# A change to a kernel

A Trainium2 kernel in raw Bass. Each change is traced through the code before it is run; then its result is given, and at the end why.

## The inputs

From the reference program:

~~~python
D_MODEL = 2048
BATCH = 1
SEQ = 256
DEPTH = 1
N_META = 16
GRID_W = 64
Q_BLOCK = 128
HEAD_DIM = 128
MIX_WIDTH = D_MODEL
A_WIDTH = MIX_WIDTH // 2
A_HEADS = A_WIDTH // HEAD_DIM
A_KV_HEADS = 2
A_GROUP = A_HEADS // A_KV_HEADS
B_WIDTH = MIX_WIDTH - A_WIDTH
B_V_DIM = HEAD_DIM
B_QK_DIM = HEAD_DIM // 2
B_HEADS = B_WIDTH // B_V_DIM
ROPE_THETA = 10000.0
NORM_EPS = 1e-6
A_Q_COLS = A_HEADS * HEAD_DIM
A_KV_COLS = A_KV_HEADS * HEAD_DIM
A_GATE_COLS = A_WIDTH
B_QK_COLS = B_HEADS * 2 * B_QK_DIM
B_V_COLS = B_HEADS * B_V_DIM
B_GATE_COLS = B_WIDTH
IN_PROJ_SIZES = (A_Q_COLS, A_KV_COLS, A_KV_COLS, A_GATE_COLS,
                 B_QK_COLS, B_QK_COLS, B_V_COLS, B_GATE_COLS)
IN_PROJ_WIDTH = sum(IN_PROJ_SIZES)
SPLIT_POINTS = tuple(int(c) for c in np.cumsum(IN_PROJ_SIZES)[:-1])
CHUNK = 64
LEFT_CHUNKS = 8
BAND = LEFT_CHUNKS + 1
N_HEADS = 16
HEAD_DIM_2 = 64
ATTN_WIDTH = N_HEADS * HEAD_DIM_2
MAX_REL = 128
POOL_WINDOWS = (2, 4, 8, 16)
EPS = 1e-6
def setup_inputs(seed=0):
    out = dict(first_inputs(seed))
    for name, value in second_inputs(seed + 1).items():
        if name != "x":
            out[name + "_2"] = value
    return out
def setup_inputs(seed=0):
    import zlib
    import numpy as np
    out = dict(_drawn_inputs(seed))
    spreads = {}
    factors = {'q_norm_g': 8.0,
     'k_norm_g': 8.0,
     'lambda_q1': 2.761,
     'lambda_k2': 8.0,
     'subln_g': 3.221,
     'post_norm_g': 3.805,
     'norm_mix_2': 7.481,
     'rel_bias_2': 30.648,
     'pool_scale_2': 8.0,
     'norm_ffn_2': 21.121,
     'norm_final_2': 7.42}
    for name, (base, spread) in spreads.items():
        noise = np.random.default_rng([zlib.crc32(name.encode()), seed]).standard_normal(out[name].shape)
        drawn = base * np.exp(spread * noise) if base else spread * noise
        out[name] = __import__('jax').numpy.asarray(drawn.astype(out[name].dtype))
    for name, factor in factors.items():
        out[name] = (out[name] * factor).astype(out[name].dtype)
    return out
~~~

## The kernel

This version passes the check below. Parts that the changes do not touch are left out, as marked.

~~~python
import numpy as np
import concourse.bass as bass
from concourse import mybir
from concourse.alu_op_type import AluOpType as ALU
F32 = mybir.dt.float32
F32R = mybir.dt.float32r
ACT = mybir.ActivationFunctionType
AX = mybir.AxisListType.X
P = 128
D = 2048
KT = D // P
TOK = 256
TT = TOK // P
# ... lines 14 to 32 left out
Q_WOUT = len(W1)
Q_W2 = Q_WOUT + 4
# ... lines 35 to 39 left out
PAIR_LOADS = (("L", 0), ("R", 0), ("L", 1), ("L", 2), ("L", 3), ("R", 1), ("R", 2), ("R", 3))
PAIR_LAST = ("v4", "c", ("L", 3), ("L", 5), ("L", 7), ("R", 3), ("R", 5), ("R", 7))
PAIR_TURN = (Q_MIX, Q_MIX + 4, Q_WO2, Q_WO2 + 2)
BRANCH_TURN = (Q_MIX + 2, Q_MIX + 3, Q_MIX + 6, Q_MIX + 7)
def pair_home(op):
    if op in ("a", "v1", "v2", "v4"):
        return 0, 0
    if op == "b":
        return 0, 1
    if op == "v3":
        return 1, 0
    if op == "c":
        return 1, 1
    return PAIR_LOADS.index((op[0], op[1] // 2)), op[1] % 2
def entry(kind, n, ops, p):
    order = []
    for op, own in zip(ops, ("a", "v1", "v2", "b")):
        order += [(kind, n, op), ("pair", p, own)]
    return order + [("pair", p, op) for op in ("v3", "c", "v4")]
def plain(p, side, first=2, last=8):
    return [("pair", p, (side, n)) for n in range(first, last)]
def branch(c, last=8):
    return [("branch", c, j) for j in range(last)]
FLAT = entry("gate", 11, (4, 5, 6, 7), 0) + plain(0, "L") + plain(0, "R") + branch(0) + branch(1, 4)
# ... lines 64 to 76 stand in the diff
    return 8 * q + (MORE if q >= Q_W2 else 0)
def w_done(p, op):
    return W_PLACE[p, op] + 1
B_FLAT = first_of(Q_MIX) - 4
PLACE = {key: B_FLAT + n for n, key in enumerate(FLAT)}
B_FF = B_FLAT + len(FLAT)
LOAD_ORDER = (("gate", 11), ("pair", 0), ("branch", 0), ("branch", 1), ("pair", 1), ("branch", 2), ("branch", 3), ("pair", 2), ("pair", 3))
def done_of(kind, n, op):
    return PLACE[kind, n, op] + 1
def unit_done(kind, n, m):
    if kind == "pair":
        return done_of(kind, n, PAIR_LAST[m])
    if kind == "gate" and m < 2:
        return first_of(Q_MIX - 1) + 2 * m + 2
    return done_of(kind, n, 2 * m + 1)
def slot_free(kind, n, m):
    if m >= 4:
        return unit_done(kind, n, m - 4)
    before = LOAD_ORDER[LOAD_ORDER.index((kind, n)) - 1]
    return unit_done(*before, m + 4 if before[0] == "pair" else m)
ORDER = (("a", 0), ("b", 0), ("g", 0), ("c", 0), ("v1", 0), ("g", 1), ("v2", 0), ("u", 0), ("v3", 0),
         ("a", 1), ("b", 1), ("v4", 0), ("c", 1), ("u", 1), ("v1", 1), ("v2", 1), ("v3", 1),
         ("a", 2), ("v4", 1), ("b", 2), ("c", 2), ("v1", 2), ("v2", 2), ("v3", 2), ("v4", 2))
# ... lines 100 to 107 left out
AT = {op: x for x, op in enumerate(ORDER)}
# ... lines 109 to 112 left out
def home_of(op):
    kind, n = op
    if kind in ("a", "v1"):
        return "gate", 1 + n, 0
    if kind in ("b", "v4"):
        return "gate", 1 + n, 1
    if kind == "v3":
        return "up", 1 + n, 0
    if kind in ("c", "v2"):
        return "up", 1 + n, 1
    return {"g": "gate", "u": "up", "d": "down"}[kind], n // 2, n % 2
def last_use(what, r):
    return max(x for x, op in enumerate(ORDER) if home_of(op)[:2] == (what, r))
# ... lines 126 to 128 left out
BANKS = {"a": ("q1",), "b": ("q2",), "c": ("q3",), "v1": ("q5",), "v2": ("q6",), "v3": ("q7",), "v4": ("q4",),
# ... lines 130 to 137 left out
TURNED = {key: n + 1 for n, key in enumerate(TURNED_ORDER)}
# ... lines 139 to 141 left out
def use_of(b, half=0):
    if b < Q_WOUT:
        return 0 if b == 0 else 2 * b - 1 + half if b <= 6 else 6 + b
    if b < Q_W2:
        return U_WOUT + b - Q_WOUT
    c = b - Q_W2
    return 23 if c == 0 else 22 + 2 * c + half if c < 5 else 32 if c == 5 else 21 + 2 * c + half if c < 8 else 29 + c
BACK = {key: n for n, key in enumerate((b, half) for b in (3, 4, 5) for half in range(2))}
EVICTED = {b: n + 1 for n, b in enumerate((7, 8, 9, 10, 11, 12) + tuple(Q_W2 + c for c in (0, 5)))}
# ... lines 151 to 164 left out
G_X, G_Y, G_H1, G_POOL, G_ATT, G_MERGED, G_H2, G_FF = 0, 8, 16, 24, 28, 32, 40, 48
LATE = {26: G_POOL, 27: G_POOL + 2}
LATE[Q_FF] = G_H2 + 6
LATE_BEFORE = {("pair", 1, ("L", 3)): G_MERGED, ("pair", 1, ("L", 6)): G_MERGED + 2, ("branch", 3, 2): G_MERGED + 4,
               ("pair", 2, ("L", 3)): G_MERGED + 6, ("pair", 3, ("L", 3)): G_H2, ("pair", 3, ("L", 6)): G_H2 + 2,
               ("pair", 3, ("R", 6)): G_H2 + 4}
STAT_AFTER = {("pair", 0, ("L", 4)): G_ATT, ("pair", 0, ("L", 7)): G_ATT + 2,
              ("pair", 1, ("L", 6)): G_MERGED, ("pair", 1, ("R", 3)): G_MERGED + 2, ("branch", 3, 4): G_MERGED + 4,
              ("pair", 2, ("L", 6)): G_MERGED + 6, ("pair", 3, ("L", 6)): G_H2, ("pair", 3, ("R", 3)): G_H2 + 2,
              ("pair", 3, ("R", 7)): G_H2 + 4}
# ... lines 175 to 183 left out
        self.engine, self.sem, self.n = engine, sem, 0
# ... lines 185 to 190 left out
def build(nc, t, out):
    from contextlib import ExitStack
    ctx = ExitStack()
    with ctx:
# ... lines 195 to 259 left out
        v2 = place("v2", [P, TT, 1024], at=o_r + 16384)
# ... lines 261 to 286 left out
        wraw = place("wraw", [P, 4, 2, P], at=o_1 + 20992)
        wshi = place("wshi", [P, 4, 2, P], F32R, at=o_1 + 25088)
        wslo = place("wslo", [P, 4, 2, P], F32R, at=o_1 + 29184)
# ... lines 290 to 358 left out
        hi_ready, lo_ready, piece_used = sem("hi_ready"), sem("lo_ready"), sem("piece_used")
# ... lines 360 to 374 left out
        evicted = sem("evicted")
# ... lines 376 to 382 left out
        ysq, post_scaled, yvar, yrstd, h1_ready, h1sq, h1var, h1rstd = (
            sem("ysq"), sem("post_scaled"), sem("yvar"), sem("yrstd"), sem("h1_ready"), sem("h1sq"), sem("h1var"),
# ... lines 385 to 394 left out
        ws_raw, ws_hi, ws_ready = sem("ws_raw"), sem("ws_hi"), sem("ws_ready")
# ... lines 396 to 408 left out
        use = {}
        def block_taken(b, half=1):
            return (evicted, EVICTED[b]) if b in EVICTED else (turned, TURNED[b, half])
        def use_taken(n):
            if n < U_MIX:
                blocks = [(b, h) for b in range(Q_MIX) for h in range(2) if use_of(b, h) == n]
                b, half = blocks[-1]
                if Q_WOUT <= b < Q_W2:
                    return post_scaled, b - Q_WOUT + 1
# ... lines 418 to 451 left out
        def stat_home(s):
            if s < G_Y:
                return xhi[:, 2 * s:2 * s + 2, 0:TOK], xlo[:, 2 * s:2 * s + 2, 0:TOK], 2 * s
            if s < G_H1:
                k = 2 * (s - G_Y)
# ... lines 457 to 482 left out
        def y_squares(act, b, tiles=range(TT)):
            c = b - Q_WOUT
            for i in tiles:
                if c == 3 and i == 0:
                    act.wait_ge(y_tile0, 1)
                else:
                    act.wait_ge(piece_used, w_done(c // 2, ("LR"[c % 2], 7)))
                if c or i:
                    act.wait_ge(ysq, TT * c + i)
                nc.scalar.activation(tmp[:, 0, :], acc[use_of(b) % 2][i][:], ACT.Square, accum_out=ssy[:, i, c:c + 1]).then_inc(ysq, 1)
        def evict2(act, prev, banks, pieces):
# ... lines 494 to 496 left out
            for i in range(TT):
                done = nc.scalar.activation(v2[:, i, prev // 5 * CW:(prev // 5 + 1) * CW], banks[i][:], ACT.Copy, scale=r2[:, i:i + 1])
            done.then_inc(evicted, 1)
# ... lines 500 to 542 left out
        def _(pe):
# ... lines 544 to 554 left out
            def pieces_by_tile(banks, stat, slots, kt0):
                for i in range(TT):
                    for n, slot in enumerate(slots):
# ... lines 558 to 613 left out
            def back_to_rows(b, half):
# ... lines 615 to 618 left out
                if (b, half) != (KVA, 0):
                    for at, tiles in ((0, KEY_TILES[0:2]), (1, KEY_TILES[2:3])):
                        if at:
                            bank = aux_bank()
                        for i, (k0, rows) in enumerate(tiles):
# ... lines 624 to 653 left out
            def tile_squares(bank, i):
                for n, kt in enumerate((0, 1, 8, 9)):
# ... lines 656 to 713 left out
            def transpose_probs(n):
                pe.wait_ge(*((exped, n + 1) if is_a(n) else (probs, n + 1 if is_b(n) else n - 7)))
                if n < ITEMS1:
                    for i in range(1 if is_b(n) else 2):
                        bank = aux_bank()
                        p = pslot(n)[:, i, :]
                        for k, (k0, rows) in enumerate(KEY_TILES):
# ... lines 721 to 730 left out
            def attend(n):
# ... lines 732 to 737 left out
                if n < ITEMS1:
# ... lines 739 to 741 left out
                    for i in range(1 if is_b(n) else 2):
                        o, w = bank[:, i * HD:(i + 1) * HD], pt[:, i, :]
                        for k, (_, rows) in enumerate(KEY_TILES):
                            done = nc.tensor.matmul(o, w[0:rows, k * P:(k + 1) * P], v[0:rows, k, c], start=k == 0, stop=k == 2)
                else:
                    pair_of = (n - ITEMS1) // 2
                    for k in range(2):
                        for h in range(2):
                            v = v2[:, k, P * pair_of + 64 * h:P * pair_of + 64 * h + 64]
# ... lines 751 to 779 left out
            for b in range(Q_WOUT):
                for j in range(8):
                    g = 8 * b + j
                    attention(g)
                    if b == Q_WOUT - 1 and j in (1, 2, 6):
                        k = (1, 2, 6).index(j)
                        pe.wait_ge(gated, (1, 1, 2)[k])
                        transpose_group(G_Y + k, ybuf, 2 * k)
# ... lines 788 to 831 left out
            def y_group(s):
                pe.wait_ge(gated, (s - G_Y) // 2 + 1)
                transpose_group(s, ybuf, 2 * (s - G_Y))
# ... lines 835 to 847 left out
            def pair_product(g, op, left, right, stat, hi, lo):
                if op == "a":
                    pair_part(g, left[0], stat, 0, start=True)
                elif op == "b":
                    pair_part(g, left[0], tiles_from(stat, 2), 0)
                elif op == "c":
                    pair_part(g, right[0], sum_of(hi, lo, 3), 0)
                elif op == "v1":
                    pair_part(g, sbank[0], sum_of(hi, lo, 0), 0, start=True)
                elif op == "v2":
                    pair_part(g, left[1], sum_of(hi, lo, 1), 0)
                elif op == "v3":
                    pair_part(g, left[1], sum_of(hi, lo, 2), 0)
                elif op == "v4":
                    pair_part(g, left[1], tiles_from(stat, 2), 1)
                else:
                    banks = left if op[0] == "L" else right
                    pair_part(g, banks[0], tiles_from(stat, 2 * op[1]), 0, last=False)
                    pair_part(g, banks[1], tiles_from(stat, 2 * op[1]), 1)
# ... lines 867 to 874 stand in the diff
                    if p == 0:
                        pe.wait_ge(stat_ready, G_Y + 2)
                if op == "v1":
                    if p == 0:
                        pe.wait_ge(attended, ITEMS1)
                        pe.wait_ge(ws_ready, 1)
                    else:
                        pe.wait_ge(w_kept, p)
                if op == "v2":
                    pe.wait_ge(w_seeded, p + 1)
                if op == "v3":
                    pe.wait_ge(w_corrected, 2 * p + 1)
                if op == "c":
                    pe.wait_ge(w_right, p + 1)
                if op == "v4":
                    pe.wait_ge(w_corrected, 2 * p + 2)
                if p == 0 and op[0] == "L":
                    pe.wait_ge(stat_ready, G_Y + op[1] + 1)
                if (p, op) == (1, ("R", 6)):
# ... lines 894 to 897 left out
                pair_product(g, op, left, right, y_stat, wshi, wslo)
# ... lines 899 to 960 left out
            for kind, n, op in FLAT:
# ... lines 962 to 975 left out
                if kind == "pair":
# ... lines 977 to 981 left out
                    if op == "v1":
# ... lines 983 to 989 left out
                    if op == "v2":
                        pe.wait_ge(seeded, n + 1)
                    if op == "v3":
# ... lines 993 to 995 left out
                    if op == "v4":
                        pe.wait_ge(corrected, 2 * n + 2)
                    if n == 2 and op in (("L", 2), ("L", 4), ("L", 6)):
# ... lines 999 to 1056 left out
            def body(i, odd):
                first, last = isinstance(i, int) and i == 0, isinstance(i, int) and i == FF_BODIES - 1
                for x, (kind, n) in enumerate(ORDER):
# ... lines 1060 to 1077 left out
                    if x == AT["v3", 0]:
# ... lines 1079 to 1098 left out
                    if kind == "v1":
                        into(x, odd, qbank["q5"], s_stat(0), 2 * n, 0)
                    if kind == "v2":
                        into(x, odd, qbank["q6"], s_stat(1), 2 * n, 0)
                    if kind == "v3":
                        into(x, odd, qbank["q7"], s_stat(2), 2 * n, 0)
                    if kind == "v4":
# ... lines 1106 to 1150 left out
        def _(sp):
            def rows(ap, n):
                return bass.AP(tensor=ap.tensor, offset=0, ap=[[0, P], [1, n]])
            def quad(q, srcs, base=None):
                for u in range(4):
                    if q == Q_W2:
                        sp.wait_ge(lo_ready, w_done(1, PAIR_LAST[u + 4]))
# ... lines 1158 to 1198 left out
            for n, name in enumerate(("lambda_q1", "lambda_k1", "lambda_q2", "lambda_k2")):
                sp.dma_start(lamt[:, n, :], rows(t[name], 64)).then_inc(lam_in, 16)
            for q in range(2, Q_WOUT):
# ... lines 1202 to 1208 left out
            for p in range(2):
                sides = {"L": column_block(t["w_out"][0], 2 * p * CW), "R": column_block(t["w_out"][0], (2 * p + 1) * CW)}
                for m, (side, r) in enumerate(PAIR_LOADS):
                    if m >= 4:
                        sp.wait_ge(lo_ready, w_done(p, PAIR_LAST[m - 4]))
                    else:
                        sp.wait_ge(lo_ready, w_done(0, PAIR_LAST[m + 4]) if p else 8 * (Q_WOUT - 1) + 2 * m + 2)
                    sp.dma_start(raw[:, m % 4], sides[side][r].rearrange("(k p) n -> p k n", p=P)).then_inc(raw_in[m % 4], 16)
            for c in range(12):
# ... lines 1218 to 1221 left out
                if c == 1:
                    sp.wait_ge(stat_ready, G_Y + 8)
                    sp.dma_start(invc[:], t["invc_t"]).then_inc(poolw_in, 16)
                    sp.dma_start(poolw[:], t["pool_w_2"][0].rearrange("g (k p) e -> p (g k) e", p=P)).then_inc(poolw_in, 16)
            def pair_loads(p, w, c0):
                sides = {"L": column_block(w, c0), "R": column_block(w, c0 + CW)}
                for m, (side, r) in enumerate(PAIR_LOADS):
                    sp.wait_ge(lo_ready, slot_free("pair", p, m))
                    sp.dma_start(raw[:, m % 4], sides[side][r].rearrange("(k p) n -> p k n", p=P)).then_inc(raw_in[m % 4], 16)
            for p in range(2):
                pair_loads(p, w2, (12 + 2 * p) * CW)
                for c in (2 * p, 2 * p + 1):
                    for u, src in enumerate(branch_block((t["w_branch_a_2"][0], t["w_branch_b_2"][0]), c * CW)):
# ... lines 1235 to 1265 left out
            for m, u in enumerate(TAIL_UNITS):
# ... lines 1267 to 1279 left out
        def _(act):
# ... lines 1281 to 1297 left out
            def stat_group(s):
                hi, _, g = stat_home(s)
                if G_ATT <= s < G_MERGED:
                    act.wait_ge(attended, ITEMS1 + 2 * (s - G_ATT + 1))
                    nc.scalar.activation(hi, yt[:, 2 * (s - G_ATT):2 * (s - G_ATT) + 2, :], ACT.Copy).then_inc(stat_hi, 1)
                    return
                if s < G_Y:
                    act.wait_ge(x_in[s], 16)
                    for k in range(2):
                        done = nc.scalar.activation(hi[:, k, :], xt[:, 2 * s + k, :], ACT.Copy, scale=gcol[:, g + k:g + k + 1])
                    done.then_inc(stat_hi, 1)
                    return
                act.wait_ge(aux_ready, use["stat", s])
                bank = aux[(use["stat", s] - 1) % 2]
                if g is None:
                    nc.scalar.activation(hi, bank[:], ACT.Copy).then_inc(stat_hi, 1)
                else:
                    if s >= G_H2:
                        for k in range(2):
                            nc.scalar.activation(rows_of[:, g - 32 + k, :], bank[:, k * TOK:(k + 1) * TOK], ACT.Copy, scale=gcol[:, g + k:g + k + 1])
                    nc.scalar.activation(hi[:, 0, :], bank[:, 0:TOK], ACT.Copy, scale=gcol[:, g:g + 1])
                    nc.scalar.activation(hi[:, 1, :], bank[:, TOK:CW], ACT.Copy, scale=gcol[:, g + 1:g + 2]).then_inc(stat_hi, 1)
# ... lines 1320 to 1357 left out
            stat_group(G_X)
# ... lines 1359 to 1361 left out
            def block1_side(b, j):
                prev = b - 1
                if j == 2 and prev in EVICTED:
# ... lines 1365 to 1376 left out
                    done.then_inc(evicted, 1)
# ... lines 1378 to 1405 left out
            def block1_rope(b, j):
# ... lines 1407 to 1413 left out
                if W1[prev][0] == "qa" and j in (3, 4, 5, 6):
                    act.wait_ge(evicted, EVICTED[prev])
# ... lines 1416 to 1429 left out
            for b in range(Q_WOUT):
                for j in range(8):
                    if b == Q_WOUT - 1 and j in (4, 5):
                        stat_group(G_Y + j - 4)
                    split(b, j)
                    attention_early(8 * b + j)
                    if b == 0 and j == 0:
                        stat_group(G_X + 1)
                    if b == 0 and 1 <= j < 7:
                        stat_group(G_X + j + 1)
# ... lines 1440 to 1454 left out
                    if b:
# ... lines 1456 to 1460 left out
                        if b == 11 and j == 5:
                            act.wait_ge(evicted, EVICTED[10])
                            for k, gate in enumerate((tmp, stg)):
# ... lines 1464 to 1466 left out
            def w_hi(p, op):
                g = W_PLACE[p, op]
                m, half = pair_home(op)
                if op in ("a", "c") or half == 0 and m > 1:
                    act.wait_ge(raw_in[m % 4], 16 * (Q_WOUT + 2 * p + m // 4 + 1))
                if op in ("v1", "v2", "v3", "v4"):
                    act.wait_ge(w_sums, 4 * p + {"v1": 1, "v3": 2, "v2": 3, "v4": 4}[op])
                act.wait_ge(piece_used, g - 3)
                nc.scalar.activation(whi[:, g % 4], pair_raw(op), ACT.Copy).then_inc(hi_ready, 1)
            def w_seed_left(p):
                act.wait_ge(piece_used, w_done(p, "a"))
                left = acc[use_of(Q_WOUT + 2 * p) % 2]
                nc.scalar.activation(left[1], left[0], ACT.Copy).then_inc(w_seeded, 1)
            def w_keep(p):
                act.wait_ge(piece_used, w_done(p, "v1"))
                if p:
                    act.wait_ge(w_corrected, 2 * p)
                nc.scalar.activation(q5[:], sbank[0][:], ACT.Copy).then_inc(w_kept, 1)
# ... lines 1485 to 1514 stand in the diff
                if (p, op) == (0, ("R", 4)):
                    y_squares(act, Q_WOUT)
                if (p, op) == (1, ("R", 4)):
                    y_squares(act, Q_WOUT + 2)
            for c in range(12):
                b = Q_W2 + c
                for j in range(4 if c == 11 else 8):
                    if c == 0 and j == 2:
                        y_squares(act, b - 1, (0,))
                        h1_hi(0, 0)
                        h1_hi(0, 1)
                        y_squares(act, b - 1, (1,))
                        h1_hi(0, 2)
                        h1_hi(0, 3)
                    split(b, j)
                    attention_early(8 * b + j)
# ... lines 1531 to 1533 left out
                    if c == 1 and j == 0:
                        stat_group(G_H1 + 7)
                    if c == 0 and j > 2:
                        stat_group(G_H1 + j - 1)
# ... lines 1538 to 1553 left out
                    if b - 1 in EVICTED and j == 2:
# ... lines 1555 to 1560 left out
                    if b in LATE and j == 6:
                        stat_group(LATE[b])
                        stat_group(LATE[b] + 1)
# ... lines 1564 to 1580 left out
            def flat_hi(kind, n, op):
# ... lines 1582 to 1593 left out
                if op in ("v1", "v2", "v3", "v4"):
                    act.wait_ge(pair_sums, 4 * n + {"v1": 1, "v3": 2, "v2": 3, "v4": 4}[op])
# ... lines 1596 to 1601 left out
            def keep_q5(p):
                act.wait_ge(piece_used, done_of("pair", p, "v1"))
# ... lines 1604 to 1616 left out
            for kind, n, op in FLAT:
                flat_hi(kind, n, op)
                if kind == "pair" and op == "v4":
# ... lines 1620 to 1624 left out
                if before[1] == ("pair", "v1"):
                    seed_left(before[0])
                if before[1] == ("pair", "v2"):
                    keep_q5(before[0])
                before = [n, (kind, op)]
                if kind == "pair" and n < 2 and op == ("R", 4):
# ... lines 1631 to 1636 left out
                if (kind, n, op) in STAT_AFTER:
                    stat_group(STAT_AFTER[kind, n, op])
                    stat_group(STAT_AFTER[kind, n, op] + 1)
                if (kind, n, op) == ("pair", 3, ("R", 2)):
                    h2_squares(0)
                if (kind, n, op) == ("pair", 3, ("R", 5)):
# ... lines 1643 to 1647 left out
            for c in range(2):
                q = Q_FF + c
                for j in range(8):
# ... lines 1651 to 1653 left out
                    if q in LATE and j == 6:
                        stat_group(LATE[q])
                        stat_group(LATE[q] + 1)
# ... lines 1657 to 1672 left out
            def hi_part(i, odd, x):
# ... lines 1674 to 1678 left out
                if op[0] in ("v1", "v2", "v3", "v4"):
                    act.wait_ge(sums_made, 12 * i + 4 * op[1] + {"v1": 1, "v3": 2, "v2": 3, "v4": 4}[op[0]])
# ... lines 1681 to 1734 left out
            for i in range(TT):
# ... lines 1736 to 1743 left out
                for n, c in enumerate(OUT_S[i]):
# ... lines 1745 to 1749 left out
        def _(dve):
            chain = Chain(dve, dve_steps)
            def split(q, j, base=None):
                g = (first_of(q) if base is None else base) + j
                if isinstance(g, int) and g < 3:
                    for k, (half_hi, half_lo) in enumerate(((first_hi, first_lo), (hi_ready, lo_ready))):
                        dve.wait_ge(half_hi, j + 1)
                        nc.vector.tensor_tensor(wlo[:, j, k], raw[:, j // 2, 2 * (j % 2) + k], whi[:, j, k].bitcast(F32),
                                                ALU.subtract).then_inc(half_lo, 1)
                    return
                dve.wait_ge(hi_ready, g + 1)
                nc.vector.tensor_tensor(wlo[:, g % 4], raw[:, j // 2, 2 * (j % 2):2 * (j % 2) + 2, :],
                                        whi[:, g % 4].bitcast(F32), ALU.subtract).then_inc(lo_ready, 1)
            def stat_group(s):
                hi, lo, g = stat_home(s)
                dve.wait_ge(stat_hi, s + 1)
                if G_ATT <= s < G_MERGED:
                    nc.vector.tensor_tensor(lo, yt[:, 2 * (s - G_ATT):2 * (s - G_ATT) + 2, :], hi.bitcast(F32), ALU.subtract).then_inc(stat_ready, 1)
                    return
                if s < G_Y:
                    for k in range(2):
                        done = nc.vector.scalar_tensor_tensor(lo[:, k, :], xt[:, 2 * s + k, :], gcol[:, g + k:g + k + 1],
                                                              hi[:, k, :].bitcast(F32), ALU.mult, ALU.subtract)
                    done.then_inc(stat_ready, 1)
                    return
                bank = aux[(use["stat", s] - 1) % 2]
                if g is None:
                    nc.vector.tensor_tensor(lo, bank[:], hi.bitcast(F32), ALU.subtract).then_inc(stat_ready, 1)
                else:
                    nc.vector.scalar_tensor_tensor(lo[:, 0, :], bank[:, 0:TOK], gcol[:, g:g + 1], hi[:, 0, :].bitcast(F32),
                                                   ALU.mult, ALU.subtract)
                    nc.vector.scalar_tensor_tensor(lo[:, 1, :], bank[:, TOK:CW], gcol[:, g + 1:g + 2], hi[:, 1, :].bitcast(F32),
                                                   ALU.mult, ALU.subtract).then_inc(stat_ready, 1)
# ... lines 1783 to 1815 left out
            def part2(n):
# ... lines 1817 to 1820 left out
                if is_b(n):
# ... lines 1822 to 1827 left out
                    nc.vector.scalar_tensor_tensor(p[:, 0, :], p[:, 0, :], rs[:, 0:1], p[:, 1, :],
                                                   ALU.mult, ALU.subtract).then_inc(probs, 1)
# ... lines 1830 to 1874 left out
            stat_group(G_X)
            def meta_parts():
# ... lines 1877 to 1881 left out
                nc.vector.tensor_tensor(xlo[:, :, TOK:KEYS], mtmp[:], xhi[:, :, TOK:KEYS].bitcast(F32),
                                        ALU.subtract).then_inc(meta_stat, 1)
            def times_gate(k):
# ... lines 1885 to 1887 left out
                else:
                    dve.wait_ge(evicted, EVICTED[9 + k])
# ... lines 1890 to 1925 left out
                    dst = turn[n % 2][:]
                else:
                    h = 4 * part + 2 * half
                    dst = ktb[:, h:h + 2, :]
                take_turned(pieces, [(dst[:, c, :], acc[use_of(block, half) % 2][c][:, 0:KEYS]) for c in range(2)], rbc[:])
            def sums_of_rows(rows_, hi, lo, dst):
                chain.after(chain.step(nc.vector.tensor_tensor(rows_[:], hi[:, 0:4, 0:TOK].bitcast(F32), lo[:, 0:4, 0:TOK].bitcast(F32), ALU.add)))
                a11, a21 = (rows_[:, 0:2, i * P:(i + 1) * P] for i in range(TT))
                a12, a22 = (rows_[:, 2:4, i * P:(i + 1) * P] for i in range(TT))
                s1, s2, s3, s4 = (dst[:, k] for k in range(4))
                chain.after(chain.step(nc.vector.tensor_tensor(s1, a21, a22, ALU.subtract)))
                chain.step(nc.vector.tensor_tensor(s3, a11, a21, ALU.subtract))
                chain.after(chain.step(nc.vector.tensor_tensor(s2, s1, a11, ALU.subtract)))
                return nc.vector.tensor_tensor(s4, a12, s2, ALU.add)
            for b in range(Q_WOUT):
                for j in range(8):
                    if b == Q_WOUT - 1 and j in (4, 5):
# ... lines 1943 to 1949 stand in the diff
                    if b == 0 and j == 0:
                        stat_group(G_X + 1)
                    if b == 0 and 1 <= j < 7:
                        stat_group(G_X + j + 1)
                    if b == 0 and j == 7:
                        meta_parts()
                    turned1(b, j)
                    if b == 3 and j == 5:
                        dve.wait_ge(lam_in, 64)
                        for k in range(2):
                            done = nc.vector.tensor_tensor_reduce(junk[:, 64 * k:64 * k + 64], lamt[:, 2 * k, :], lamt[:, 2 * k + 1, :], 1.0, 0.0,
                                                                  ALU.mult, ALU.add, lsum[:, k:k + 1])
                            if k == 0:
                                s = chain.step(done)
                        done.then_inc(lam_sums, 1)
                    if b == 3 and j == 7:
                        dve.wait_ge(consts_in, 80)
# ... lines 1967 to 1991 left out
                    if b == 4 and j == 1:
                        dve.wait_ge(lam_exp, 1)
                        chain.after(chain.step(nc.vector.tensor_tensor(lam, lsum[:, 0:1], lsum[:, 1:2], ALU.subtract)))
                        nc.vector.tensor_scalar(lam, lam, LAMBDA_INIT, None, ALU.add).then_inc(lam_ready, 1)
                    attention(8 * b + j)
                    if (b, j) in GATE_STEPS:
                        times_gate(GATE_STEPS.index((b, j)))
            def h1_lo(i, kt):
                dve.wait_ge(*h1_part_done(i, kt, h1_first_hi, stat_hi))
                bank = sbank[kt // 2] if kt % 2 else aux[(use["h1", i, kt // 2] - 1) % 2]
                part = slice(i * P, (i + 1) * P)
                nc.vector.scalar_tensor_tensor(hlo[:, kt, part], bank[:, 0:P], gcol[:, 16 + kt:17 + kt],
                                               hhi[:, kt, part].bitcast(F32), ALU.mult, ALU.subtract).then_inc(h1_part_ready(i, kt)[0], 1)
            def post_scale_tile(i):
                cs = slice(3 * CW, 4 * CW)
                dve.wait_ge(ysq, 7 + i)
                done = nc.vector.tensor_tensor(ybuf[:, i, cs], acc[use_of(Q_WOUT + 3) % 2][i][:], grow[:, cs], ALU.mult)
                if i:
                    done.then_inc(post_scaled, 1)
            def post_scale(b):
                c = b - Q_WOUT
                if c == 0:
# ... lines 2014 to 2021 stand in the diff
                dve.wait_ge(sq, n)
                chain.after(chain.step(nc.vector.reduce_sum(dst, src, AX)))
                nc.vector.tensor_scalar(dst, dst, 1.0 / D, EPS, ALU.mult, ALU.add).then_inc(sem_out, 1)
            def w_lo(p, op):
                g = W_PLACE[p, op]
                dve.wait_ge(hi_ready, g + 1)
                nc.vector.tensor_tensor(wlo[:, g % 4], pair_raw(op), whi[:, g % 4].bitcast(F32), ALU.subtract).then_inc(lo_ready, 1)
            def w_sum(kind, p):
                b11, b21, b12, b22 = (raw[:, m, 2 * half:2 * half + 2, :] for m in range(2) for half in range(2))
                if kind == "v1":
                    dve.wait_ge(raw_in[1], 16 * (Q_WOUT + 2 * p + 1))
                    nc.vector.tensor_tensor(b11, b11, b12, ALU.add).then_inc(w_sums, 1)
                if kind == "v3":
                    nc.vector.tensor_tensor(b12, b12, b22, ALU.add).then_inc(w_sums, 1)
                if kind == "v2":
                    dve.wait_ge(w_sums, 4 * p + 1)
                    nc.vector.tensor_tensor(b11, b11, b22, ALU.add).then_inc(w_sums, 1)
                if kind == "v4":
                    dve.wait_ge(w_sums, 4 * p + 3)
                    nc.vector.tensor_tensor(b11, b11, b21, ALU.add).then_inc(w_sums, 1)
            def w_without_u2(p):
                dve.wait_ge(piece_used, w_done(p, "v2"))
                dve.wait_ge(w_kept, p + 1)
                if p:
                    dve.wait_ge(w_right, p)
                nc.vector.tensor_tensor(less_u2[:], q5[:], acc[use_of(Q_WOUT + 2 * p) % 2][1], ALU.subtract).then_inc(w_corrected, 1)
            def w_without_u3(p):
                dve.wait_ge(piece_used, w_done(p, "v3"))
# ... lines 2050 to 2065 stand in the diff
                if op == "v2":
# ... lines 2067 to 2078 stand in the diff
                    stat_group(G_Y + 6)
# ... lines 2080 to 2089 stand in the diff
                cs = slice(c0, c1)
                for i in tiles:
                    x = xres[:, i, cs]
                    nc.vector.scalar_tensor_tensor(x, ybuf[:, i, cs], rp[:, i:i + 1], x, ALU.mult, ALU.add).then_inc(h1_ready, 1)
            def home2(c):
                h = W2[c] % 2 * 4
                dst, scale = ((q2t, SCALE_B), (k2t, 1.0), None, (ut, 1.0))[W2[c] // 2]
                return dst[:, h:h + 4, :], scale
            def summed2(c, j):
                if j == 6 and Q_W2 + c in SUMMED:
                    take_sum(Q_W2 + c, 0, first_of(Q_W2 + c) + 4, home2(c)[0][:, 0:2, :])
                if j == 2 and Q_W2 + c - 1 in SUMMED:
                    take_sum(Q_W2 + c - 1, 1, first_of(Q_W2 + c), home2(c - 1)[0][:, 2:4, :])
                if j == 3 and Q_W2 + c - 1 in SUMMED:
                    dst, scale = home2(c - 1)
                    take_scaled(Q_W2 + c - 1, dst, rbc2[:], scale)
            for c in range(12):
                b = Q_W2 + c
                for j in range(4 if c == 11 else 8):
                    if c == 0 and j == 2:
                        dve.wait_ge(post_scaled, 3)
                        dve.wait_ge(xres_in, 16)
                        total(ssy[:, 0, :], rp[:, 0:1], yvar, ysq, 7)
# ... lines 2113 to 2119 left out
                        total(ssy[:, 1, :], rp[:, 1:2], yvar, ysq, 8)
# ... lines 2121 to 2129 left out
                    if c == 0 and j == 3:
                        stat_group(G_H1 + 2)
# ... lines 2132 to 2136 left out
                    if c == 0 and j > 2:
                        stat_group(G_H1 + j)
# ... lines 2139 to 2152 left out
                    if c == 11 and j == 3:
                        dve.wait_ge(hs_hi, 1)
                        nc.vector.tensor_tensor(hslo[:], hraw[:], hshi[:].bitcast(F32), ALU.subtract).then_inc(hs_ready, 1)
                    if b in LATE and j == 6:
                        stat_group(LATE[b])
                        stat_group(LATE[b] + 1)
# ... lines 2159 to 2170 left out
            def ff_stat(i, buf):
                for k in range(2):
                    dve.wait_ge(stat_hi, G_FF + 2 * i + k + 1)
                    nc.vector.tensor_tensor(flo[buf][:, 2 * k:2 * k + 2, :], ff_bank[k][:],
                                            fhi[buf][:, 2 * k:2 * k + 2, :].bitcast(F32), ALU.subtract).then_inc(stat_ready, 1)
# ... lines 2176 to 2179 left out
            def flat_lo(kind, n, op):
# ... lines 2181 to 2183 left out
                nc.vector.tensor_tensor(wlo[:, g % 4], source, whi[:, g % 4].bitcast(F32), ALU.subtract).then_inc(lo_ready, 1)
            def pair_sum(kind, when, p):
                b11, b21, b12, b22 = (raw[:, m, 2 * half:2 * half + 2, :] for m in range(2) for half in range(2))
                if kind == "v1":
                    dve.wait_ge(raw_in[1], 16 * (when + 1))
                    nc.vector.tensor_tensor(b11, b11, b12, ALU.add).then_inc(pair_sums, 1)
                if kind == "v3":
                    nc.vector.tensor_tensor(b12, b12, b22, ALU.add).then_inc(pair_sums, 1)
                if kind == "v2":
                    dve.wait_ge(pair_sums, 4 * p + 1)
                    nc.vector.tensor_tensor(b11, b11, b22, ALU.add).then_inc(pair_sums, 1)
                if kind == "v4":
                    dve.wait_ge(pair_sums, 4 * p + 3)
                    nc.vector.tensor_tensor(b11, b11, b21, ALU.add).then_inc(pair_sums, 1)
            def without_u2(p):
                dve.wait_ge(piece_used, done_of("pair", p, "v2"))
# ... lines 2200 to 2202 left out
                nc.vector.tensor_tensor(less_u2[:], q5[:], acc[U_PAIR[p] % 2][1], ALU.subtract).then_inc(corrected, 1)
            def without_u3(p):
                dve.wait_ge(piece_used, done_of("pair", p, "v3"))
# ... lines 2206 to 2211 left out
                nc.vector.tensor_tensor(acc[(U_PAIR[p] + 1) % 2][1], q5[:], acc[U_PAIR[p] % 2][1], ALU.subtract).then_inc(corrected, 1)
            def left_sums(n):
# ... lines 2214 to 2217 left out
                chain.after(chain.step(nc.vector.tensor_tensor(s1, a21, a22, ALU.subtract)))
                chain.step(nc.vector.tensor_tensor(s3, a11, a21, ALU.subtract))
                chain.after(chain.step(nc.vector.tensor_tensor(s2, s1, a11, ALU.subtract)))
                nc.vector.tensor_tensor(s4, a12, s2, ALU.add).then_inc(s_raw, 1)
            for kind, n, op in FLAT:
                flat_lo(kind, n, op)
                if kind == "pair":
                    if op == "a":
                        pair_sum("v1", PAIR_TURN[n], n)
                        pair_sum("v3", PAIR_TURN[n], n)
                    if op == "v1":
                        pair_sum("v2", PAIR_TURN[n], n)
                    if op == "v2":
                        pair_sum("v4", PAIR_TURN[n], n)
                    if op == "v3":
# ... lines 2233 to 2237 left out
                    if op == "v4":
                        without_u3(n)
                    if n in (1, 2) and op == ("L", 2):
                        pair_merge(dve, 2 * n - 1)
                    if n > 1 and op == ("R", 4):
                        h2_add(2 * (n - 2))
                    if n == 3 and op == ("R", 6):
                        left_sums(0)
                if kind == "branch":
# ... lines 2247 to 2250 left out
                    if n == 2 and op == 2:
                        dve.wait_ge(piece_used, done_of("pair", 1, ("R", 7)))
                        sums_of_rows(mrows, mhi, mlo, mraw).then_inc(m_raw, 1)
                    if n == 2 and op == 6:
                        dve.wait_ge(m_hi, 1)
                        nc.vector.tensor_tensor(mslo[:], mraw[:], mshi[:].bitcast(F32), ALU.subtract).then_inc(m_ready, 1)
                if (kind, n, op) in STAT_AFTER:
                    stat_group(STAT_AFTER[kind, n, op])
                    stat_group(STAT_AFTER[kind, n, op] + 1)
            def left_lo(n):
                dve.wait_ge(s_hi, n + 1)
                nc.vector.tensor_tensor(slo[:, :, 2 * n:2 * n + 2], sraw[n][:], shi[:, :, 2 * n:2 * n + 2].bitcast(F32), ALU.subtract).then_inc(s_ready, 1)
            for c in range(2):
                q = Q_FF + c
                for j in range(8):
# ... lines 2266 to 2268 left out
                    if q in LATE and j == 6:
                        stat_group(LATE[q])
                        stat_group(LATE[q] + 1)
# ... lines 2272 to 2281 left out
                    if c == 1 and j == 3:
                        nc.vector.tensor_tensor(draw[:], rows_of[:, 0:4, 0:P], rows_of[:, 0:4, P:TOK], ALU.subtract).then_inc(s_raw, 1)
                    if c == 1 and j == 4:
                        left_lo(2)
            def holes_lo():
                dve.wait_ge(s_hi, GROUPS + 1)
                nc.vector.tensor_tensor(holes(hlo), draw[:].rearrange("p (a k) c -> p a k c", k=2), holes(hhi).bitcast(F32), ALU.subtract).then_inc(s_ready, 1)
            def lo_part(i, odd, x):
# ... lines 2290 to 2292 left out
                nc.vector.tensor_tensor(lo, raw_piece(UNIT[what, r], half), hi.bitcast(F32), ALU.subtract).then_inc(lo_ready, 1)
            def right_sum(kind, n, i):
# ... lines 2295 to 2297 left out
                if kind == "v1":
# ... lines 2299 to 2301 left out
                if kind == "v3":
                    nc.vector.tensor_tensor(b12, b12, b22, ALU.add).then_inc(sums_made, 1)
                if kind == "v2":
                    dve.wait_ge(sums_made, made + 2)
                    nc.vector.tensor_tensor(b22, b22, b11, ALU.add).then_inc(sums_made, 1)
                if kind == "v4":
                    dve.wait_ge(sums_made, made + 3)
                    nc.vector.tensor_tensor(b21, b21, b22, ALU.add).then_inc(sums_made, 1)
            def combine(step, i):
# ... lines 2311 to 2321 left out
                if step == 4:
                    dve.wait_ge(combined, 7 * i + 3)
                    nc.vector.tensor_tensor(fprod[:, 0, :], fprod[:, 0, :], uu[:, 0], ALU.subtract).then_inc(combined, 1)
# ... lines 2325 to 2331 left out
                if step == 7:
                    nc.vector.tensor_tensor(fprod[:, 1, :], sq[:, 1], uu[:, 1], ALU.subtract).then_inc(combined, 1)
# ... lines 2334 to 2339 left out
            def body(i, odd):
                first, last = isinstance(i, int) and i == 0, isinstance(i, int) and i == FF_BODIES - 1
                for x in range(NB):
# ... lines 2343 to 2347 left out
                    for n in range(GROUPS):
                        if x == AT["a", n]:
                            right_sum("v1", n, i)
                        if x == AT["a", n] + 1:
                            right_sum("v3", n, i)
                        if x == AT["c", n]:
                            right_sum("v2", n, i)
                        if x == AT["c", n] + 1:
                            right_sum("v4", n, i)
# ... lines 2357 to 2405 left out
            for j in range(8):
                dve.wait_ge(hi_ready, B_TAIL + j + 1)
                nc.vector.tensor_tensor(late_slot(wlo, late_lo, j), raw_piece(TAIL_UNITS[j // 2], j % 2),
                                        late_slot(whi, late_hi, j).bitcast(F32), ALU.subtract).then_inc(lo_ready, 1)
# ... lines 2410 to 2422 left out
        def _(pool):
# ... lines 2424 to 2433 left out
            def rotate(r, src, rows, heads, table):
                queries = r >= 3
                if queries:
                    pool.wait_ge(evicted, EVICTED[7 + (r - 3) // 2])
# ... lines 2438 to 2499 left out
            for g in range(8 * Q_WOUT):
# ... lines 2501 to 2507 left out
            for w in range(4):
# ... lines 2509 to 2526 left out
                nc.gpsimd.tensor_tensor(u, src, u, ALU.subtract).then_inc(pooled, 1)
# ... lines 2528 to 2536 left out
def tables():
# ... lines 2538 to 2546 left out
    for n, (tab, i) in enumerate([(cos, 0), (cos, 1), (sin, 0), (sin, 1), (cos, 0), (cos, 1), (cos, 2), (sin, 0), (sin, 1), (sin, 2)]):
# ... lines 2548 to 2576 left out
~~~

## The check

Each version is built for the chip and then run in the instruction-level simulator with its race detector on. The run must end, and the outputs must be finite and agree with the reference within bounds. A version can fail by a data race, a semaphore race, a deadlock, NaN or inf, wrong values, a read of memory that it has not written, or a refusal by the build. The simulator fills memory that was never written with NaN and refuses most reads of bytes that still belong to an earlier tile. The race detector takes semaphore waits and drains, with what follows from them, as order. Queue order serves between TensorE's matmuls and transposes, except in the row-tile case below; on another engine it does not order a compute instruction's write after an earlier compute instruction's read, whatever the distance. It also counts as data races, when nothing orders them, two engines on one PSUM bank and 32-partition quadrant, reads included; two matmuls from different row tiles of one tiling mode into one bank and quadrant; and two Pool instructions in which different Q7 cores both read or both write the same 16 partitions, the cores being counted from each operand's start partition. A wait on an engine's compute instruction covers its earlier compute instructions. Most reads of SBUF or PSUM bytes last written under another tensor's name are refused, padding included.

## Change 1, to the kernel above

~~~diff
--- before.py
+++ after.py
@@ -64,13 +64,13 @@
 FLAT += entry("branch", 1, (4, 5, 6, 7), 1) + plain(1, "L") + plain(1, "R") + branch(2) + branch(3, 4)
 FLAT += entry("branch", 3, (4, 5, 6, 7), 2) + plain(2, "L") + plain(2, "R", 2, 4)
 FLAT += entry("pair", 2, (("R", 4), ("R", 5), ("R", 6), ("R", 7)), 3) + plain(3, "L") + plain(3, "R")
-W_ENTRY = ("a", "v1", "v2", "b", "v3", "c", "v4")
+W_ENTRY = (("a", "v1", "v2", "b", "v3", "c", "v4"), ("a", "v1", "v2", "v3", "b", "c", "v4"))
 def w_plain(p, side, first=2, last=8):
     return [(p, (side, n)) for n in range(first, last)]
-W_SEQ = [(0, op) for op in W_ENTRY] + w_plain(0, "L") + w_plain(0, "R", 2, 4)
-for n, own in enumerate(W_ENTRY[:4]):
+W_SEQ = [(0, op) for op in W_ENTRY[0]] + w_plain(0, "L") + w_plain(0, "R", 2, 4)
+for n, own in enumerate(W_ENTRY[1][:4]):
     W_SEQ += [(0, ("R", 4 + n)), (1, own)]
-W_SEQ += [(1, op) for op in W_ENTRY[4:]] + w_plain(1, "L") + w_plain(1, "R")
+W_SEQ += [(1, op) for op in W_ENTRY[1][4:]] + w_plain(1, "L") + w_plain(1, "R")
 W_PLACE = {key: 8 * Q_WOUT + n for n, key in enumerate(W_SEQ)}
 MORE = len(W_SEQ) - 32
 def first_of(q):
@@ -867,8 +867,8 @@
             for p, op in W_SEQ:
                 g = W_PLACE[p, op]
                 left, right = acc[use_of(Q_WOUT + 2 * p) % 2], acc[use_of(Q_WOUT + 2 * p + 1) % 2]
-                if p == 0 and op in ("a", "v2", ("L", 4)):
-                    for s in {"a": (3, 4), "v2": (5,), ("L", 4): (6, 7)}[op]:
+                if p == 0 and op in ("a", ("L", 3), ("L", 4)):
+                    for s in {"a": (3, 4), ("L", 3): (5,), ("L", 4): (6, 7)}[op]:
                         y_group(G_Y + s)
                 if op == "a":
                     pe.wait_ge(*use_taken(use_of(Q_WOUT + 2 * p) - 2))
@@ -1485,30 +1485,36 @@
             def w_seed_right(p):
                 act.wait_ge(w_corrected, 2 * p + 1)
                 if p:
+                    act.wait_ge(ysq, 3)
                     act.wait_ge(post_scaled, 2)
+                else:
+                    act.wait_ge(evicted, EVICTED[Q_WOUT - 1])
                 nc.scalar.activation(acc[use_of(Q_WOUT + 2 * p + 1) % 2][0], less_u2[:], ACT.Copy).then_inc(w_right, 1)
             for p, op in W_SEQ:
                 if (p, op) == (0, "a"):
                     act.wait_ge(ws_raw, 1)
                     nc.scalar.activation(wshi[:], wraw[:], ACT.Copy).then_inc(ws_hi, 1)
+                if (p, op) == (1, "v4"):
+                    y_squares(act, Q_WOUT + 1, (0,))
                 w_hi(p, op)
-                if (p, op) == (0, "v1"):
+                if (p, op) == (0, "a"):
                     stat_group(G_Y + 2)
                 if (p, op) == (0, "v2"):
                     block1_side(Q_WOUT, 2)
                     act.dma_start(grow[:], bass.AP(tensor=t["post_norm_g"].tensor, offset=0, ap=[[0, P], [1, D]])).then_inc(grow_in, 16)
-                    stat_group(G_Y + 3)
-                    stat_group(G_Y + 4)
                 if (p, op) == (0, "b") or (p, op) == (0, ("R", 6)):
                     w_seed_left(1 if op != "b" else 0)
                 if (p, op) == (0, "v3") or (p, op) == (0, ("R", 7)):
                     w_keep(1 if op != "v3" else 0)
-                if (p, op) == (0, "c"):
-                    stat_group(G_Y + 5)
-                if (p, op) == (1, "c"):
-                    y_squares(act, Q_WOUT + 1)
                 if op == "v4":
                     w_seed_right(p)
+                if (p, op) == (1, "v4"):
+                    y_squares(act, Q_WOUT + 1, (1,))
+                if (p, op) == (0, ("L", 2)):
+                    stat_group(G_Y + 3)
+                    stat_group(G_Y + 4)
+                if (p, op) == (0, ("L", 3)):
+                    stat_group(G_Y + 5)
                 if (p, op) == (0, ("L", 6)):
                     stat_group(G_Y + 6)
                     stat_group(G_Y + 7)
@@ -1943,7 +1949,7 @@
                         stat_group(G_Y + j - 4)
                     split(b, j)
                     attention_early(8 * b + j)
-                    if (b, j) == (Q_WOUT - 1, 6):
+                    if (b, j) == (Q_WOUT - 1, 5):
                         dve.wait_ge(attended, ITEMS1)
                         dve.wait_ge(stat_ready, G_Y + 2)
                         sums_of_rows(wrows, yhi, ylo, wraw).then_inc(ws_raw, 1)
@@ -2014,8 +2020,11 @@
                     dve.wait_ge(grow_in, 16)
                     dve.wait_ge(stat_ready, G_Y + 8)
                 cs = slice(c * CW, (c + 1) * CW)
-                for i in range(TT):
-                    dve.wait_ge(ysq, TT * c + i + 1)
+                for i in (1, 0) if c == 1 else range(TT):
+                    if (c, i) == (1, 1):
+                        dve.wait_ge(piece_used, w_done(0, ("R", 7)))
+                    else:
+                        dve.wait_ge(ysq, TT * c + i + 1)
                     done = nc.vector.tensor_tensor(ybuf[:, i, cs], acc[use_of(b) % 2][i][:], grow[:, cs], ALU.mult)
                 done.then_inc(post_scaled, 1)
             def total(src, dst, sem_out, sq, n):
@@ -2050,16 +2059,21 @@
                 if p == 0:
                     dve.wait_ge(evicted, EVICTED[Q_WOUT - 1])
                 else:
+                    dve.wait_ge(ysq, 4)
                     dve.wait_ge(post_scaled, 2)
                 nc.vector.tensor_tensor(acc[use_of(Q_WOUT + 2 * p + 1) % 2][1], q5[:], acc[use_of(Q_WOUT + 2 * p) % 2][1],
                                         ALU.subtract).then_inc(w_corrected, 1)
             for p, op in W_SEQ:
+                if (p, op) == (0, "a"):
+                    dve.wait_ge(ws_hi, 1)
+                    nc.vector.tensor_tensor(wslo[:], wraw[:], wshi[:].bitcast(F32), ALU.subtract).then_inc(ws_ready, 1)
+                if (p, op) == (1, "v4"):
+                    post_scale(Q_WOUT + 1)
                 w_lo(p, op)
                 if op == "a":
+                    w_sum("v1", p)
                     if p == 0:
-                        dve.wait_ge(ws_hi, 1)
-                        nc.vector.tensor_tensor(wslo[:], wraw[:], wshi[:].bitcast(F32), ALU.subtract).then_inc(ws_ready, 1)
-                    w_sum("v1", p)
+                        stat_group(G_Y + 2)
                     w_sum("v3", p)
                 if op == "v1":
                     w_sum("v2", p)
@@ -2067,12 +2081,12 @@
                     w_sum("v4", p)
                 if op == "v3":
                     w_without_u2(p)
-                if (p, op) == (0, "v1"):
-                    stat_group(G_Y + 2)
-                if (p, op) == (0, "b"):
+                if op == "v4":
+                    w_without_u3(p)
+                if (p, op) == (0, ("L", 2)):
                     stat_group(G_Y + 3)
                     stat_group(G_Y + 4)
-                if (p, op) == (0, "c"):
+                if (p, op) == (0, ("L", 3)):
                     stat_group(G_Y + 5)
                     times_gate(3)
                 if (p, op) == (0, ("L", 6)):
@@ -2080,10 +2094,6 @@
                     stat_group(G_Y + 7)
                 if (p, op) == (0, ("R", 4)):
                     post_scale(Q_WOUT)
-                if (p, op) == (1, "c"):
-                    post_scale(Q_WOUT + 1)
-                if op == "v4":
-                    w_without_u3(p)
                 if (p, op) == (1, ("R", 4)):
                     post_scale(Q_WOUT + 2)
             def h1_chunk(c0, c1, tiles=range(TT)):
~~~

### Trace

1. The hunks in order.
 - `W_ENTRY` becomes two orders; pair 1 now runs a, v1, v2, v3, b, c, v4. `W_SEQ` and `W_PLACE` follow.
 - PE: `y_group(5)` moves from "v2" to L3 (aux banks).
 - ACT: `w_seed_right` gains waits on `ysq` 3 or `evicted`; the `G_Y+2..5` stat groups move; `y_squares` of block 1 splits into tile 0 before `w_hi(1,"v4")` and tile 1 after `w_seed_right(1)`.
 - DVE: `sums_of_rows` moves from (12,6) to (12,5).
 - DVE: `post_scale` of c=1 runs tiles 1, 0, and tile 1 waits on `piece_used`.
 - DVE: `w_without_u3(1)` gains `ysq` 4; `wslo`, stat groups, `times_gate(3)` and `post_scale(Q_WOUT+1)` move.

2. Pair 1 order by hand. Positions: R4=0, a=1, R5=2, v1=3, R6=4, v2=5, R7=6, v3=7, b=8, c=9, v4=10, L2=11. The old list had b=7 and v3=8, so the length and `MORE` are unchanged. All `w_done` values come from `W_PLACE`, so they move along.

3. Raw slots. Does the new order free a slot too early? Slot 0 holds a, v1, v2, v4 and b, and slot 1 holds v3 and c. Loads wait on `PAIR_LAST`, namely "v4" for slot 0 (position 10, after b at 8) and "c" for slot 1 (position 9, after v3 at 7). The sum for v2 reads b22 after `w_lo(v1)`, and the sum for v4 reads b21 after `w_lo(v2)`; both precede those releases on DVE. `w_hi(1,"v3")` waits `w_sums` 4+2=6, an increment that follows DVE's `raw_in[1]` wait. This closes.

4. Is PSUM arithmetic kept by v3 before b? "b" adds to `left[0]`; v2, v3 and v4 add to `left[1]`. `w_seed_left(1)` reads `left[0]` after a, and v2 waits `w_seeded` 2, so b at 8 cannot spoil the seed. v3 waits `w_corrected` 3, which `w_without_u2(1)` increments after reading `left[1]`. `w_without_u3(1)` reads `left[1]` after `w_done(1,"v3")`, and v4 waits `w_corrected` 4. The values are the same.

5. Could PE, ACT and DVE stall around positions 7 to 10? `w_hi` at position g needs piece g-4 done.
 - v3 on PE needs `w_corrected` 3. DVE issues it after `w_lo(v3)`, with `w_kept` 2 from ACT after `w_hi(0,R7)` and `w_right` 1 from pair 0. Position 5 is done by then.
 - c on PE needs `w_right` 2. ACT reaches `w_seed_right(1)` after `w_hi(v4)`, which needs only position 6 (R7) and `w_sums` 8; that sum is issued after `w_lo(v2)`.
 - `w_seed_right(1)` needs `post_scaled` 2. DVE runs `post_scale(Q_WOUT+1)` before `w_lo(v4)`, after `w_lo(c)`; `w_hi(c)` needs position 5. No wait leads back to c.
 - v4 on PE needs `w_corrected` 4, which needs `ysq` 4 from ACT's tile 1 square, issued after the seed and independent of PE past R7.
 No cycle here.

6. Bank conflicts on pair 0's right banks, whose successors are pair 1's right banks. ACT squares tile 0 (`right[0]`) after R7 is done, giving `ysq` 3. DVE meanwhile reads tile 1 (`right[1]`): another bank. DVE's tile 0 then waits TT*1+0+1=3, after ACT's read. `post_scaled` 2 is put on the last instruction, tile 0, and a wait on it covers tile 1. ACT waits for it, then writes `right[0]`, then squares `right[1]` after DVE finished reading it. DVE writes `right[1]` only after `ysq` 4. The PSUM skill page counts two engines reading one bank and quadrant as a collision; each such pair here has a wait between.

7. The square counter: c=1, i=0 waits `ysq` 2; i=1 waits 3; block 2 waits 4 and 5. `tmp[:, 0, :]` is thus rewritten in order. All increments come from ACT, one at a time, so thresholds 3 and 4 are unambiguous.

8. Pair 0's start. DVE waits `ws_hi` before `w_lo(0,"a")`; ACT issues `wshi` before `w_hi(0,"a")`. DVE then does `w_sum("v1")`, `stat_group(G_Y+2)`, `w_sum("v3")`. ACT's stat group follows `w_hi(a)` and needs PE's transpose at (12,6), earlier in PE's stream. ACT's next `w_hi(v1)` needs `w_sums` 1, issued before DVE's stat wait. It closes.

9. The aux banks, assuming a two-bank rotation as `% 2` shows. PE at "a" makes groups 3 and 4; the bank of group 4 needs group 2 consumed, now done under op "a" on both readers without PE's product. Groups 3 and 4 are consumed at L2; PE makes 5 at L3, needing 3; ACT and DVE consume 5 after their L3 split. `times_gate(3)` follows on DVE, and PE at L4 waits `gated` 4 for group 6.
 Products: L2 waits `stat_ready` `G_Y+3`, met at "a"; L3 waits `G_Y+4`, met after `w_lo(L2)`; L5 waits `G_Y+6`, met after `w_lo(L3)`; L6 waits `G_Y+7`, met after `w_lo(L6)`. Of PE's pieces, `w_hi(L6)` needs only L2 finished. The `stat_hi` order 2, 3, 4, 5, 6, 7 is unchanged.

10. `times_gate` against `tmp`: might y_squares overwrite a gate still being read? The first square waits for (0,L7), whose `stat_ready` `G_Y+8` follows `times_gate(3)` on DVE. It is ordered. `evicted` for block 12 comes from `block1_side` at (0,"v2"), well before L3.

11. The new `evicted` wait in `w_seed_right(0)`: that increment comes from ACT itself at "v2", ahead of v4. It cannot hang.

12. `sums_of_rows` at (12,5). `stat_ready` `G_Y+2`: `stat_group(G_Y+1)` runs at the top of the same DVE trip, so it holds. `attended` `ITEMS1` is the open question: if the last attend needs DVE's `attention(8*12+5)`, issued after this wait, or a later split, DVE would hang. The schedule that places attends is left out. The printed lines show split (12,5) issued before the wait, so PE can finish through that piece. No printed line shows an attend after it.
 `wrows` and `wraw` are written one trip earlier; their earlier tenants are unseen too, though the `attended` wait stays in front of them. `yhi` and `ylo` groups 0 and 1 are complete.

13. Weighing. The riskiest new access is `w_seed_right(1)` writing `right[0]`, closed by `act.wait_ge(post_scaled, 2)`, with `ysq` 4 closing the write to `right[1]`. What remains is the earlier `attended` wait, a possible hang that rests on unseen lines only. The printed lines contain no fault, so a pass is forecast.

Verdict before the run: it passes the check (chance of passing: 77 in 100).

### Result

The version passed the check. It also gave the right result on a Trainium2 chip.

## Why change 1 passed

A near version failed with a data race:

~~~text
PsumBankConflict: PSUM bank conflict (core 0): Activation READ(acc0) and the earlier DVE READ(acc0) both use PSUM bank 0, partitions 0-31, and nothing orders them: the earlier instruction is DVE instruction #464 and engine Activation is only synchronized with DVE instructions through #459.
Prior Instruction I-11847 : DVE TensorTensor wait:S[piece_used]>=126 out=[dt.float32@ybuf_53_set+512:[[4096, 128], [1, 512]]] in=[dt.float32@acc0_set:[[1024, 128], [1, 512]], dt.float32@grow_79_set+512:[[2048, 128], [1, 512]]] op=AluOpType.mult 
[cut]
~~~

From that version to this one:

~~~diff
--- before.py
+++ after.py
@@ -2021,6 +2021,6 @@
                     dve.wait_ge(stat_ready, G_Y + 8)
                 cs = slice(c * CW, (c + 1) * CW)
-                for i in range(TT):
-                    if c == 1:
+                for i in (1, 0) if c == 1 else range(TT):
+                    if (c, i) == (1, 1):
                         dve.wait_ge(piece_used, w_done(0, ("R", 7)))
                     else:
~~~

The easiest place to break is the pair of readers of block `Q_WOUT + 1`'s two PSUM banks: ScalarE squares a tile in `y_squares(act, Q_WOUT + 1, (0,))` while VectorE scales tiles in `post_scale(Q_WOUT + 1)`. The rule comes from the stated check, the message and the PSUM page alike: two engines may not use one bank and quadrant unordered, even for two reads.

The passing version runs `for i in (1, 0) if c == 1`. Tile 1 waits only for `w_done(0, ("R", 7))`, and ScalarE is then on tile 0, another bank. Tile 0 takes the else branch, `ysq` at least 2*1+0+1 = 3, which the square of tile 0 raises. In the other direction, `act.wait_ge(post_scaled, 2)` holds ScalarE's seed write and its later square of tile 1.

The near version waited on `piece_used` for both tiles, tile 0 first. Its message shows that read: `wait:S[piece_used]>=126`, `ybuf` at +512 (c=1, tile 0), `acc0`. Recounted, (0, R7) is entry 21 of `W_SEQ` after 8*13 = 104, so `w_done` is 126. The message names ScalarE's read of `acc0`, but that instruction's own line is cut; it is likely the square of tile 0.

The trace in hindsight. The forecast was right. Step 6 decided it: it set the square of tile 0 beside the scaling of tile 1, then closed tile 0 with `ysq` 3, tile 1's later square with `post_scaled` 2, and the write to `right[1]` with `ysq` 4. Step 7's thresholds 2, 3, 4 and 5 recount correctly, as do step 2's positions 0 to 11.

Step 9 assumed the two-bank aux rotation from `% 2`. Step 12 rested on left-out lines for `attended` reaching `ITEMS1` by (12, 5) and for the earlier tenants of `wrows` and `wraw`. The pass settles both doubts for this build; the chip run gave the right result as well.

To carry over. When two engines both read the same PSUM tiles and a change reorders or splits those reads, check each tile's bank for a wait between the two reads, since a wait on the producing matmul alone does not order the readers.
